# FFN stage: the order in which the opening weight tile's Strassen-style partial sums are read out of PSUM, and the semaphore counts that go with it

A Trainium2 kernel in raw Bass, reviewed for correctness before it was run.

## The reference

~~~python
import jax, jax.numpy as jnp
from jax import lax
import numpy as np
D_MODEL = 1024
BATCH = 1
SEQ = 1024
DEPTH = 1
DEC_BATCH = 8
DEC_SEQ = 8
PAST_LEN = 2048
PAGE_SIZE = 128
HEAD_DIM = 64
MIX_WIDTH = D_MODEL
RET_HEADS = MIX_WIDTH // 2 // HEAD_DIM
SWA_HEADS = MIX_WIDTH // 2 // HEAD_DIM
SWA_KV_HEADS = 2
SWA_GROUP = SWA_HEADS // SWA_KV_HEADS
WINDOW = 128
SWA_BLOCK = WINDOW
RET_CHUNK = 128
D_FF = ((8 * D_MODEL // 3 + 127) // 128) * 128
RET_W = RET_HEADS * HEAD_DIM
SWA_W = SWA_HEADS * HEAD_DIM
KV_W = SWA_KV_HEADS * HEAD_DIM
IN_COLS = 4 * RET_W + SWA_W + 2 * KV_W
LN_EPS = 1e-5
GN_EPS = 1e-5
DN_ALPHA = (2.0 * DEPTH) ** 0.25
DN_BETA = (8.0 * DEPTH) ** -0.25
kernel_name = "hymba_retention_swa_sink_macaron_deepnorm_step"
def _layer_norm(x, g, b):
    xf = x.astype(jnp.float32)
    mu = jnp.mean(xf, axis=-1, keepdims=True)
    var = jnp.mean(jnp.square(xf - mu), axis=-1, keepdims=True)
    return ((xf - mu) * lax.rsqrt(var + LN_EPS) * g.astype(jnp.float32) + b.astype(jnp.float32)).astype(x.dtype)
def _swiglu(x, w_gate, w_up, w_down):
    return (jax.nn.silu(x @ w_gate) * (x @ w_up)) @ w_down
def _project_in(h, w_in):
    B, S = h.shape[:2]
    proj = h @ w_in
    cuts = [RET_W, 2 * RET_W, 3 * RET_W, 4 * RET_W, 4 * RET_W + SWA_W, 4 * RET_W + SWA_W + KV_W]
    rq, rk, rv, rg, sq, sk, sv = jnp.split(proj, cuts, axis=-1)
    heads = lambda t, n: t.reshape(B, S, n, HEAD_DIM)
    return (heads(rq, RET_HEADS), heads(rk, RET_HEADS), heads(rv, RET_HEADS), rg,
            heads(sq, SWA_HEADS), heads(sk, SWA_KV_HEADS), heads(sv, SWA_KV_HEADS))
def _retention(q, k, v, s0, chunk):
    B, S = q.shape[:2]
    nc = S // chunk
    shp = (B, nc, chunk, RET_HEADS, HEAD_DIM)
    qf = q.astype(jnp.float32).reshape(shp)
    kf = (k.astype(jnp.float32) * HEAD_DIM ** -0.5).reshape(shp)
    vf = v.astype(jnp.float32).reshape(shp)
    log_g = jnp.log1p(-jnp.exp2(-5.0 - jnp.arange(RET_HEADS, dtype=jnp.float32)))
    idx = jnp.arange(chunk, dtype=jnp.float32)
    diff = idx[:, None] - idx[None, :]
    causal = diff >= 0
    dmask = jnp.where(causal[None], jnp.exp(jnp.where(causal, diff, 0.0)[None] * log_g[:, None, None]), 0.0)
    scores = jnp.einsum('bnihd,bnjhd->bnhij', qf, kf) * dmask
    intra = jnp.einsum('bnhij,bnjhe->bnihe', scores, vf)
    k_w = jnp.exp((chunk - 1.0 - idx)[:, None] * log_g[None, :])
    kv = jnp.einsum('bnjhd,bnjhe->nbhde', kf * k_w[:, :, None], vf)
    g_c = jnp.exp(chunk * log_g)[None, :, None, None]
    def step(s, kv_n):
        return g_c * s + kv_n, s
    s_final, s_start = lax.scan(step, s0, kv)
    q_w = jnp.exp((idx + 1.0)[:, None] * log_g[None, :])
    inter = jnp.einsum('bnihd,nbhde->bnihe', qf * q_w[:, :, None], s_start)
    return (intra + inter).reshape(B, S, RET_HEADS, HEAD_DIM), s_final
def _head_group_norm(o, gain):
    mu = jnp.mean(o, axis=-1, keepdims=True)
    var = jnp.mean(jnp.square(o - mu), axis=-1, keepdims=True)
    y = (o - mu) * lax.rsqrt(var + GN_EPS)
    return y.reshape(o.shape[:2] + (RET_W,)) * gain.astype(jnp.float32)
def _sink_attention(q, k, v, dist, valid, sinks):
    qg = q.astype(jnp.float32).reshape(q.shape[:-2] + (SWA_KV_HEADS, SWA_GROUP, HEAD_DIM))
    s = jnp.einsum('...qngd,...knd->...ngqk', qg, k.astype(jnp.float32)) * HEAD_DIM ** -0.5
    slopes = jnp.exp2(-8.0 / SWA_HEADS * jnp.arange(1, SWA_HEADS + 1, dtype=jnp.float32))
    s = s - slopes.reshape(SWA_KV_HEADS, SWA_GROUP, 1, 1) * dist
    s = jnp.where(valid, s, -jnp.inf)
    sink = sinks.astype(jnp.float32).reshape(SWA_KV_HEADS, SWA_GROUP, 1)
    m = jnp.maximum(jnp.max(s, axis=-1), sink)
    p = jnp.exp(s - m[..., None])
    denom = jnp.sum(p, axis=-1) + jnp.exp(sink - m)
    o = jnp.einsum('...ngqk,...knd->...qngd', p / denom[..., None], v.astype(jnp.float32))
    return o.reshape(q.shape[:-2] + (SWA_HEADS, HEAD_DIM))
def _swa_prompt(q, k, v, sinks):
    B, S = q.shape[:2]
    nb = S // SWA_BLOCK
    qb = q.reshape(B, nb, SWA_BLOCK, SWA_HEADS, HEAD_DIM)
    kb = k.reshape(B, nb, SWA_BLOCK, SWA_KV_HEADS, HEAD_DIM)
    vb = v.reshape(B, nb, SWA_BLOCK, SWA_KV_HEADS, HEAD_DIM)
    shift = lambda t: jnp.concatenate([jnp.zeros_like(t[:, :1]), t[:, :-1]], axis=1)
    kk = jnp.concatenate([shift(kb), kb], axis=2)
    vv = jnp.concatenate([shift(vb), vb], axis=2)
    i = jnp.arange(SWA_BLOCK)
    j = jnp.arange(2 * SWA_BLOCK)
    dist = i[:, None] + SWA_BLOCK - j[None, :]
    within = (dist >= 0) & (dist <= WINDOW)
    has_prev = jnp.arange(nb) > 0
    valid = within[None] & (has_prev[:, None, None] | (j >= SWA_BLOCK)[None, None, :])
    o = _sink_attention(qb, kk, vv, dist.astype(jnp.float32), valid[:, None, None], sinks)
    return o.reshape(B, S, SWA_HEADS, HEAD_DIM)
def _swa_sample(q, k, v, k_buf, v_buf, sinks):
    T = q.shape[1]
    kk = jnp.concatenate([k_buf.astype(k.dtype), k], axis=1)
    vv = jnp.concatenate([v_buf.astype(v.dtype), v], axis=1)
    i = jnp.arange(T)
    j = jnp.arange(WINDOW + T)
    dist = i[:, None] + WINDOW - j[None, :]
    valid = (dist >= 0) & (dist <= WINDOW)
    o = _sink_attention(q, kk, vv, dist.astype(jnp.float32), valid, sinks)
    return o, kk[:, T:], vv[:, T:]
def _mixer(h, w_in, w_out, gn_w, sinks, ret_state=None, k_buf=None, v_buf=None):
    B, S = h.shape[:2]
    rq, rk, rv, rg, sq, sk, sv = _project_in(h, w_in)
    if ret_state is None:
        s0 = jnp.zeros((B, RET_HEADS, HEAD_DIM, HEAD_DIM), jnp.float32)
        o_ret, s_new = _retention(rq, rk, rv, s0, RET_CHUNK)
        o_swa = _swa_prompt(sq, sk, sv, sinks)
        new_k, new_v = sk[:, -WINDOW:], sv[:, -WINDOW:]
    else:
        o_ret, s_new = _retention(rq, rk, rv, ret_state.astype(jnp.float32), S)
        o_swa, new_k, new_v = _swa_sample(sq, sk, sv, k_buf, v_buf, sinks)
    y_ret = jax.nn.silu(rg.astype(jnp.float32)) * _head_group_norm(o_ret, gn_w)
    merged = jnp.concatenate([y_ret, o_swa.reshape(B, S, SWA_W)], axis=-1).astype(h.dtype)
    return merged @ w_out, s_new.astype(h.dtype), new_k, new_v
def _decoder_layer(x, ln_g, ln_b, w_in, gn_w, sinks, w_out, f1g, f1u, f1d, f2g, f2u, f2d,
                   ret_state=None, k_buf=None, v_buf=None):
    x = _layer_norm(DN_ALPHA * x + 0.5 * _swiglu(x, f1g, f1u, f1d), ln_g[0], ln_b[0])
    m, s_new, new_k, new_v = _mixer(x, w_in, w_out, gn_w, sinks, ret_state, k_buf, v_buf)
    x = _layer_norm(DN_ALPHA * x + m, ln_g[1], ln_b[1])
    x = _layer_norm(DN_ALPHA * x + 0.5 * _swiglu(x, f2g, f2u, f2d), ln_g[2], ln_b[2])
    return x, s_new, new_k, new_v
def setup_inputs(seed: int = 0) -> dict:
    key = jax.random.key(seed)
    ks = jax.random.split(key, 18)
    n = lambda i, shape: jax.random.normal(ks[i], shape, jnp.float32)
    return {
        "x_prompt": n(0, (BATCH, SEQ, D_MODEL)),
        "x_sample": n(1, (DEC_BATCH, DEC_SEQ, D_MODEL)),
        "state_ret": 0.5 * n(2, (DEPTH, DEC_BATCH, RET_HEADS, HEAD_DIM, HEAD_DIM)),
        "cache_swa_k": n(3, (DEPTH, DEC_BATCH, WINDOW, SWA_KV_HEADS, HEAD_DIM)),
        "cache_swa_v": n(4, (DEPTH, DEC_BATCH, WINDOW, SWA_KV_HEADS, HEAD_DIM)),
        "ln_gain": 1.0 + 0.02 * n(5, (DEPTH, 3, D_MODEL)),
        "ln_bias": 0.02 * n(6, (DEPTH, 3, D_MODEL)),
        "w_in": n(7, (DEPTH, D_MODEL, IN_COLS)) * D_MODEL ** -0.5,
        "ret_gn_w": 1.0 + 0.02 * n(8, (DEPTH, RET_W)),
        "swa_sinks": 0.5 * n(9, (DEPTH, SWA_HEADS)),
        "w_out": n(10, (DEPTH, MIX_WIDTH, D_MODEL)) * (MIX_WIDTH ** -0.5 * DN_BETA),
        "ffn1_gate": n(11, (DEPTH, D_MODEL, D_FF)) * D_MODEL ** -0.5,
        "ffn1_up": n(12, (DEPTH, D_MODEL, D_FF)) * D_MODEL ** -0.5,
        "ffn1_down": n(13, (DEPTH, D_FF, D_MODEL)) * (D_FF ** -0.5 * DN_BETA),
        "ffn2_gate": n(14, (DEPTH, D_MODEL, D_FF)) * D_MODEL ** -0.5,
        "ffn2_up": n(15, (DEPTH, D_MODEL, D_FF)) * D_MODEL ** -0.5,
        "ffn2_down": n(16, (DEPTH, D_FF, D_MODEL)) * (D_FF ** -0.5 * DN_BETA),
    }
def reference(x_prompt, x_sample, state_ret, cache_swa_k, cache_swa_v, ln_gain, ln_bias, w_in,
              ret_gn_w, swa_sinks, w_out, ffn1_gate, ffn1_up, ffn1_down, ffn2_gate, ffn2_up, ffn2_down):
    yp, ys = x_prompt, x_sample
    sp_list, kp_list, vp_list, ss_list, ks_list, vs_list = [], [], [], [], [], []
    for l in range(DEPTH):
        params = (ln_gain[l], ln_bias[l], w_in[l], ret_gn_w[l], swa_sinks[l], w_out[l],
                  ffn1_gate[l], ffn1_up[l], ffn1_down[l], ffn2_gate[l], ffn2_up[l], ffn2_down[l])
        yp, sp, kp, vp = _decoder_layer(yp, *params)
        ys, s_s, k_s, v_s = _decoder_layer(ys, *params, ret_state=state_ret[l],
                                           k_buf=cache_swa_k[l], v_buf=cache_swa_v[l])
        sp_list.append(sp); kp_list.append(kp); vp_list.append(vp)
        ss_list.append(s_s); ks_list.append(k_s); vs_list.append(v_s)
    state_ret_prompt = jnp.stack(sp_list, axis=0)
    cache_swa_k_prompt = jnp.stack(kp_list, axis=0)
    cache_swa_v_prompt = jnp.stack(vp_list, axis=0)
    state_ret_sample = jnp.stack(ss_list, axis=0)
    cache_swa_k_sample = jnp.stack(ks_list, axis=0)
    cache_swa_v_sample = jnp.stack(vs_list, axis=0)
    return (yp, ys, state_ret_prompt, cache_swa_k_prompt, cache_swa_v_prompt,
            state_ret_sample, cache_swa_k_sample, cache_swa_v_sample)
_drawn_inputs = setup_inputs
def setup_inputs(seed=0):
    import zlib
    import numpy as np
    out = dict(_drawn_inputs(seed))
    spreads = {}
    factors = {'ret_gn_w': 8.0, 'swa_sinks': 7.676}
    for name, (base, spread) in spreads.items():
        noise = np.random.default_rng([zlib.crc32(name.encode()), seed]).standard_normal(out[name].shape)
        drawn = base * np.exp(spread * noise) if base else spread * noise
        out[name] = __import__('jax').numpy.asarray(drawn.astype(out[name].dtype))
    for name, factor in factors.items():
        out[name] = (out[name] * factor).astype(out[name].dtype)
    return out
~~~

## The kernel before

This version passed the check below.

Parts that the change does not touch are left out, as marked.

~~~python
from contextlib import ExitStack
import numpy as np
import concourse.bass as bass
from concourse import mybir
F32 = mybir.dt.float32
F32R = mybir.dt.float32r
ACT = mybir.ActivationFunctionType
ALU = mybir.AluOpType
AX = mybir.AxisListType
P = 128
D_MODEL = 1024
D_FF = 2816
KT = D_MODEL // P
FT = D_FF // P
SEQ = 1024
DEC_BATCH, DEC_SEQ = 8, 8
DEC = DEC_BATCH * DEC_SEQ
TOK = SEQ + DEC
HEADS, HD = 8, 64
PAIRS = HEADS // 2
KVH = 2
GROUP = HEADS // KVH
WINDOW = 128
BLOCKS = SEQ // P
EPS = 1e-5
ALPHA = 2.0 ** 0.25
QSCALE = HD ** -0.5
MASKED = -1e30
CHUNKS = [(0, 362), (362, 726), (726, TOK)]
CW = max(b - a for a, b in CHUNKS)
RET, SWA = 0, 1
# ... lines 32 to 108 left out
FFN_CHUNKS = [(0, 384), (384, 768), (768, TOK)]
BLOCK = 384
HALF_K = KT // 2
HALF = 512
FOUR = 4
DOWN_TILES = 20
ROUNDS = DOWN_TILES // FOUR
SETS = DOWN_TILES // 2
PRODUCTS = {"P1": ("A11", "B11"), "P2": ("A12", "B21"), "P5": ("S1", "T1"), "P3": ("S4", "B22"), "P6": ("S2", "T2"),
            "P7": ("S3", "T3"), "P4": ("A22", "T4")}
H_SUMS_AT = {"S1": 0, "S2": HALF, "S3": 2 * HALF, "S4": 3 * HALF}
H_SUMS = 4 * HALF + DEC
D_SUMS_AT = {"T1": (0, 0), "T3": (0, HALF), "T4": (1, 0), "T2": (1, HALF)}
class FfnBuffers:
    def __init__(self, nc, tag, at, xh, xl, x_raw, extra_at):
# ... lines 124 to 143 left out
        self.b12_lo = put("b12_lo", at["sums0"] + 4 * HALF_K * BLOCK, [P, HALF_K, BLOCK], F32R)
        self.h_full = put("h_full", at["h_full"], [P, 2, TOK])
        self.p1, self.u2, self.u3, self.up0, self.up1, self.g1 = (
            put(f"part{n}", at["parts"] + 4 * BLOCK * n, [P, BLOCK]) for n in range(6))
        self.h_sums = put("h_sums", at["pair_sums"], [P, H_SUMS])
# ... lines 149 to 162 left out
        self.last_d_raw, self.last_d_lo = m.put_raw_and_low(tag + "last_d", [P, 2, 2 * HALF])
        m = Layout(nc, at["h_full"])
        self.last_h_hi = m.put(tag + "last_h_hi", [P, 2, SEQ], F32R)
        self.last_d_hi = m.put(tag + "last_d_hi", [P, 2, 2 * HALF], F32R)
def load_stage(core, buffers, x_in, small_in, small, eps, eps_twice):
    sem = lambda n: core.semaphore("load_" + n)
# ... lines 169 to 171 left out
    LOW_K, HIGH_K = slice(0, HALF_K), slice(HALF_K, KT)
    C0, C1, C2 = (slice(a, b) for a, b in FFN_CHUNKS)
    lead_loaded = [sem(f"lead_loaded{h}") for h in range(2)]
    second_loaded, last_loaded = sem("second_loaded"), sem("last_loaded")
    small_loaded, filled, summed = map(sem, ("small_loaded", "filled", "summed"))
    hi_done, lo_done = sem("hi_done"), sem("lo_done")
    def sync_lead(sp, h):
        k = (LOW_K, HIGH_K)[h]
        sp.dma_start(lead[:, k, :], x_in[:, k, C0]).then_inc(lead_loaded[h], 16)
    def sync_second(sp):
        sp.dma_start(x_raw[:, :, C1], x_in[:, :, C1]).then_inc(second_loaded, 16)
# ... lines 183 to 191 left out
    def scalar_lead(act, h):
        k = (LOW_K, HIGH_K)[h]
        act.wait_ge(lead_loaded[h], 16)
        act.activation(xh[:, k, C0], lead[:, k, :], ACT.Copy).then_inc(hi_done, 1)
    def scalar_second(act):
        act.wait_ge(second_loaded, 16)
# ... lines 198 to 211 left out
    def vector_lead(dve, h):
        k = (LOW_K, HIGH_K)[h]
        dve.wait_ge(hi_done, h + 1)
        dve.tensor_tensor(xl[:, k, C0], lead[:, k, :], xh[:, k, C0].bitcast(F32), ALU.subtract).then_inc(lo_done, 1)
    def vector_second(dve):
        b12, b22 = x_raw[:, LOW_K, C1], x_raw[:, HIGH_K, C1]
# ... lines 218 to 260 left out
def ffn_stage(core, tag, buffers, w_in, h_rows, h_sums_rows, d_sums_rows, rows_in, fold, acc, wait_high, wait_x, norm,
              room=None, banks_free=None, first_norm=None, prefetch=None, earlier=None):
    GATE, UP, DOWN = range(3)
    ADD, SUB = ALU.add, ALU.subtract
    C0, C1, C2 = (slice(a, b) for a, b in FFN_CHUNKS)
    b_ = buffers
    used = {}
    def sem(n):
        used[n] = earlier.used[n] if earlier else core.semaphore("ffn_" + n)
        return used[n]
    xh, xl, h_full = b_.xh, b_.xl, b_.h_full
    staged = [[sem(f"staged{s}{j}") for j in range(2)] for s in range(2)]
    gu_hi, gu_lo, sums_done = sem("gu_hi"), sem("gu_lo"), sem("sums_done")
    gu_done, silu_done = sem("gu_done"), sem("silu_done")
    parts_done, h_done = sem("parts_done"), sem("h_done")
    h_stored = [sem(f"h_stored{s}") for s in range(2)]
    h_sums_stored, d_sums_stored, d_pair_in = sem("h_sums_stored"), sem("d_sums_stored"), sem("d_pair_in")
# ... lines 278 to 284 left out
    STEADY = ("P1", "P6", "P7", "P2", "P4", "P5", "G2", "P3", "U2")
    DIRECT = {"G0": 1, "U0": 3, "G1": 4, "U1": 6, "G2": 7, "U2": 9}
    DIRECT_BANK = {"G0": 0, "U0": 2, "G1": 1, "U1": 3, "G2": 4, "U2": 5}
    OPENING = ("P1", "P2", "G2", "U2", "P6", "P7", "P5", "P4", "P3")
    BANK = {"P1": 0, "P2": 0, "P6": 1, "P7": 2, "P4": 2, "P5": 3, "P3": 3, "G2": 4, "U2": 5}
    MORE = ("P2", "P4", "P3")
    S_AT = {"P6": 0, "P7": 1, "P5": 2, "P3": 3}
    PER_TILE, SILUS, PARTS = len(STEADY), 4, 5
    ALL = PER_TILE * FT
    def multiplied(f, name):
        if isinstance(f, int) and f == 0:
            return gu_done, DIRECT[name]
        order = OPENING if isinstance(f, int) and f == 1 else STEADY
        return gu_done, PER_TILE * f + order.index(name) + 1
    def parted(f, n):
        return parts_done, PARTS * (f - 1) + n
    Q_ORDER = ("P1", "P6", "P2", "P7", "D0", "P5", "P4", "P3", "D1")
    FIRST_OF = {"P1": 0, "P6": 4, "P2": 8, "P7": 12, "D0": 16, "P5": 17, "P4": 21, "P3": 25, "D1": 29}
    PREPARED_FIRST = ("P1", "P2", "P6", "P7", "P5", "P4", "P3")
    PREPARED = ("P6", "P1", "P2", "P5", "P4", "P7", "P3")
    PER_ROUND = 30
    LAST_FROM = PER_ROUND * ROUNDS
    SUMS, PAIR_SUMS = 4, 5
    MERGED = PAIR_SUMS * SETS
    TOTALS = [(staged[0] + staged[1] + h_stored, 16 * (FT // 2)), ([gu_hi, gu_lo], 4 * FT), ([sums_done], 4 * FT - 4),
              ([gu_done], ALL), ([silu_done], SILUS * FT), ([parts_done], PARTS * (FT - 1)), ([h_done], 3 * FT),
              ([h_sums_stored, d_sums_stored, d_pair_in], 16 * SETS), (list(operands_in.values()), 32 * ROUNDS),
              ([dec_in], 48 * ROUNDS), ([last_in], 32), ([rows_loaded[0]], 48), ([rows_loaded[1]], 32),
# ... lines 313 to 324 left out
    def weights_of(f, j, n=1):
        if isinstance(f, int):
            return w_in[f, :, j, :]
        return w_in[bass.ds(f, 1), :, j, :].rearrange("a p n -> (a p) n")
    def gate_raw(f, s):
        return b_.gate0 if isinstance(f, int) and f == 0 else b_.w_raw[s][GATE]
    def downed(q, name, t=None):
        n = FIRST_OF[name] + (t if t is not None else 0 if name in ("D0", "D1") else 3)
# ... lines 333 to 340 left out
    def store_tile(sp, f, s):
        sp.wait_ge(*past(h_done, 3 * f + 3))
        to = h_rows[f, :, :] if isinstance(f, int) else h_rows[bass.ds(f, 1), :, :].rearrange("a p n -> (a p) n")
        sp.dma_start(to, h_full[:, s, :]).then_inc(h_stored[s], 16)
    def load_down_pair(sp, q):
        if not isinstance(q, int) or q > 1:
            sp.wait_ge(*past(d_sums_stored, 16 * q - 16))
        rows = w_in[2 * q - 2:2 * q, :, DOWN, :] if isinstance(q, int) else w_in[bass.ds(2 * q - 2, 2), :, DOWN, :]
        sp.dma_start(b_.d_sums[:, :, :], rows.rearrange("f p n -> p f n")).then_inc(d_pair_in, 16)
    def one_pair(rows, q):
        return rows[q - 1, :, :] if isinstance(q, int) else rows[bass.ds(q - 1, 1), :, :].rearrange("a p n -> (a p) n")
    def store_h_sums(sp, q):
        sp.wait_ge(*past(left_sums, PAIR_SUMS * q))
# ... lines 354 to 390 left out
    def sync(sp):
        def step(f, s, q):
            sp.wait_ge(*past(gu_done, PER_TILE * f))
            load_tile(sp, f + 1, 1 - s)
            store_tile(sp, f - 1, 1 - s)
            if isinstance(f, int) and f == 1:
                return
            if s == 0:
# ... lines 399 to 420 left out
        load_operand(sp, 0, "T2")
        sp.wait_ge(*past(*multiplied(FT - 1, "P5")))
        load_rows(sp, 0, 0)
        load_rows(sp, 4, 1)
# ... lines 425 to 455 left out
    def round_tile(act, f, s, j, use):
        act.wait_ge(*past(staged[s][j], 16 * (use + 1)))
        act.activation(flat(b_.w_hi[s][j]), flat(gate_raw(f, s) if j == GATE else b_.w_raw[s][UP]), ACT.Copy)\
           .then_inc(gu_hi, 2 if isinstance(f, int) and f == 0 else 1)
    def round_sums(act, f, s):
        act.wait_ge(*past(sums_done, 4 * f))
        for n in (0, 2):
            copy(act, b_.s_hi[s][:, n:n + 2, :, :], b_.s_raw[s][:, n:n + 2, :, :], gu_hi)
    def copy_p1(act, f):
        act.wait_ge(*past(*multiplied(f, "P1")))
        if not isinstance(f, int) or f > 1:
            act.wait_ge(*past(*parted(f, -4)))
        copy(act, b_.p1[:, :], core.banks[0][:, 0:BLOCK], silu_done)
    def silu_first(act, f, s, use=0):
        act.wait_ge(*past(*multiplied(f, "P2")))
        if not isinstance(f, int) or f >= 2:
            act.wait_ge(*past(h_stored[s], 16 * use))
            if s == 0:
                act.wait_ge(*past(left_sums, PAIR_SUMS * use))
        act.activation(h_full[:, s, C0], core.banks[0][:, 0:BLOCK], ACT.Silu).then_inc(silu_done, 1)
    def silu_direct(act, f, s):
        act.wait_ge(*past(*multiplied(f, "G2")))
        act.activation(h_full[:, s, C2], core.banks[4][:, 0:TOK - 2 * BLOCK], ACT.Silu).then_inc(silu_done, 1)
    def silu_second(act, f, s):
        act.wait_ge(*past(*parted(f, 5)))
        act.activation(h_full[:, s, C1], b_.g1[:, :], ACT.Silu).then_inc(silu_done, 1)
    def scalar_early(act, j):
        round_tile(act, 0, 0, j, 0)
    def first_silu(act, c):
        act.wait_ge(*past(*multiplied(0, f"G{c}")))
        a, b = FFN_CHUNKS[c]
        act.activation(h_full[:, 0, a:b], core.banks[DIRECT_BANK[f"G{c}"]][:, 0:b - a], ACT.Silu)\
           .then_inc(silu_done, 1 if c else 2)
    def second_weights(act):
        round_tile(act, 1, 1, GATE, 0)
# ... lines 491 to 550 left out
    def split_tile(pool, f, s, j):
        direct = isinstance(f, int) and f == 0
        pool.wait_ge(*past(gu_hi, 2 * j + 2 if direct else 4 * f + j + 1))
        if not direct:
# ... lines 555 to 615 left out
    def direct(pe, name, within=None):
        j, c = "GU".index(name[0]), int(name[1])
        out = core.banks[DIRECT_BANK[name]][:, 0:FFN_CHUNKS[c][1] - FFN_CHUNKS[c][0]]
        x_hi, x_lo = ([t[:, k, FFN_CHUNKS[c][0]:FFN_CHUNKS[c][1]] for k in range(KT)] for t in (xh, xl))
# ... lines 620 to 625 left out
        for k in range(KT):
            pe.matmul(out, b_.w_lo[0][j][:, k, :], x_hi[k], start=False, stop=False)
        if within:
            within(pe)
        for k in range(KT):
            wait_x(pe, name, k)
            mm = pe.matmul(out, b_.w_hi[0][j][:, k, :], x_lo[k], start=False, stop=k == KT - 1)
        mm.then_inc(gu_done, 1 if j == GATE else 2)
    def product(pe, f, s, name):
        hi, lo = operands(s, name)
        x_hi, x_lo = tokens(name)
        n = x_hi[0].shape[-1]
        out = core.banks[BANK[name]][:, 0:n]
        first, last = name not in MORE, len(hi) - 1
        for k in range(len(hi)):
            pe.matmul(out, hi[k], x_hi[k], start=first and k == 0, stop=False, skip_group_check=not first)
            pe.matmul(out, hi[k], x_lo[k], start=False, stop=False, skip_group_check=not first)
            mm = pe.matmul(out, lo[k], x_hi[k], start=False, stop=k == last, skip_group_check=not first)
        mm.then_inc(gu_done, 1)
    def operands(s, name):
        if name in S_AT:
            return tuple([t[:, S_AT[name], k, :] for k in range(HALF_K)] for t in (b_.s_hi[s], b_.s_lo[s]))
        j = UP if name in ("P4", "U2") else GATE
        ks = {"P1": range(HALF_K), "P2": range(HALF_K, KT), "P4": range(HALF_K, KT)}.get(name, range(KT))
        return tuple([t[s][j][:, k, :] for k in ks] for t in (b_.w_hi, b_.w_lo))
    def tokens(name):
        if name in ("P5", "P6", "P4"):
            n = ("P5", "P6", "P4").index(name)
            return tuple([t[n][:, k, :] for k in range(HALF_K)] for t in (b_.extra_hi, b_.extra_lo))
        k0, k1, c = {"P1": (0, HALF_K, C0), "P2": (HALF_K, KT, C0), "P7": (0, HALF_K, C1), "P3": (HALF_K, KT, C1),
                     "G2": (0, KT, C2), "U2": (0, KT, C2)}[name]
        return tuple([t[:, k, c] for k in range(k0, k1)] for t in (xh, xl))
    def tensor(pe, before={}, within={}):
        STEADY_LO = {"P1": 1, "P2": 1, "G2": 1, "P6": 2, "P7": 2, "P4": 3, "U2": 3, "P5": 4, "P3": 4}
        OPENING_LO = {"P1": 1, "P2": 1, "G2": 1, "U2": 2, "P4": 2, "P6": 3, "P7": 3, "P5": 4, "P3": 4}
        def ready(f, name):
            opening = isinstance(f, int) and f == 1
            if name == "P2":
                pe.wait_ge(*past(silu_done, SILUS * f + 1))
            elif name == "P4":
                pe.wait_ge(*past(*parted(f, 2)))
            elif name == "P3":
                pe.wait_ge(*past(*parted(f, 4)))
            elif opening:
                pe.wait_ge(*past(*{"P1": (silu_done, 2), "P6": (silu_done, 3), "G2": (silu_done, 4), "P7": (h_done, 1),
                                   "P5": (h_done, 2), "U2": (h_done, 3)}[name]))
            else:
                pe.wait_ge(*past(*{"P1": (silu_done, SILUS * f - 2), "P6": parted(f, -4), "P7": parted(f, -2),
                                   "P5": parted(f, 0), "G2": (silu_done, SILUS * f - 1), "U2": (h_done, 3 * f)}[name]))
            pe.wait_ge(*past(gu_lo, 4 * f + (OPENING_LO if opening else STEADY_LO)[name]))
        def step(f, s, q):
            for name in STEADY:
                ready(f, name)
                product(pe, f, s, name)
        if banks_free:
            pe.wait_ge(*banks_free)
        for name in DIRECT:
            if name in before:
                before[name](pe)
            pe.wait_ge(*past(gu_hi, 2 if name[0] == "G" else 4))
            direct(pe, name, within.get(name))
        for name in OPENING:
            if name in ("P6", "P7", "P5", "P4"):
                wait_x(pe, name, 0)
            ready(1, name)
            product(pe, 1, 1, name)
        pairs(pe, step)
        step(FT - 2, 0, 0)
        step(FT - 1, 1, 0)
        for q in range(ROUNDS):
            for name in Q_ORDER:
                if name in ("D0", "D1"):
                    decode(pe, q, name)
                else:
                    group(pe, q, name)
        def turn(p):
            norm.turn(pe, p)
        for p in range(TOKEN_TILES):
            last_down(pe, p)
            if 2 <= p <= 7:
                turn(p - 2)
    def bank_set(q, name):
        return (("P1", "P6", "P2", "P7", "P5", "P4", "P3").index(name) + q) % 2
    def down_bank(q, name, t):
        if name in ("D0", "D1"):
            return core.banks[4 * bank_set(q, "P2" if name == "D0" else "P4") + 3]
        return core.banks[4 * bank_set(q, name) + t]
    def bank_free(pe, q, name, t):
        if name == "P1":
            if q:
                pe.wait_ge(*past(*(read_of(q - 1, "P4", t) if t < 3 else read_of(q - 1, "D1"))))
            else:
                pe.wait_ge(*past(*((silu_done, SILUS * FT - 2), parted(FT, -4), parted(FT, -2), parted(FT, 0))[t]))
        elif name == "P6":
            if q:
                pe.wait_ge(*past(*read_of(q - 1, "P3", t)))
            elif t < 2:
                pe.wait_ge(*past(*((silu_done, SILUS * FT - 1), (h_done, 3 * FT))[t]))
        elif name in ("D0", "D1"):
            pe.wait_ge(*past(*read_of(q, {"D0": "P2", "D1": "P4"}[name], 3)))
# ... lines 726 to 771 left out
                    high, low = b_.last_h_hi[:, g, P * t:P * t + P], b_.last_h_lo[:, g, P * t:P * t + P]
                pe.matmul(out[:, :], high, w_h, start=g == 0, stop=False)
                if t == BLOCKS and g == 0:
                    pe.matmul(out[0:DEC, :], fold[:, :], acc[:, BLOCKS, d], start=False, stop=False)
                pe.matmul(out[:, :], low, w_h, start=False, stop=False)
                mm = pe.matmul(out[:, :], high, w_l, start=False, stop=g == 1)
            mm.then_inc(down_done, 1)
    def sum_tile(dve, f, s, use):
        for j in range(2):
            dve.wait_ge(*past(staged[s][j], 16 * (use + 1)))
        gate, up, to = gate_raw(f, s), b_.w_raw[s][UP], b_.s_raw[s]
        a11, a12, a21, a22 = (w[:, k:k + HALF_K, :] for w in (gate, up) for k in (0, HALF_K))
        s1, s2, s3, s4 = (to[:, S_AT[n], :, :] for n in ("P5", "P6", "P7", "P3"))
        dve.tensor_tensor(s1, a21, a22, ADD).then_inc(sums_done, 1)
        dve.tensor_tensor(s3, a11, a21, SUB).then_inc(sums_done, 1)
        dve.wait_ge(*past(sums_done, 4 * f - 3))
        dve.tensor_tensor(s2, s1, a11, SUB).then_inc(sums_done, 1)
        dve.wait_ge(*past(sums_done, 4 * f - 1))
        dve.tensor_tensor(s4, a12, s2, SUB).then_inc(sums_done, 1)
    def first_multiply(dve, c):
        a, b = FFN_CHUNKS[c]
        dve.wait_ge(*past(silu_done, c + 2))
        dve.wait_ge(*past(*multiplied(0, f"U{c}")))
        dve.tensor_tensor(h_full[:, 0, a:b], core.banks[DIRECT_BANK[f"U{c}"]][:, 0:b - a], h_full[:, 0, a:b],
                          ALU.mult).then_inc(h_done, 1)
    def first_sums(dve):
        sum_tile(dve, 1, 1, 0)
    def vector(dve):
        bank = lambda name: core.banks[BANK[name]][:, 0:BLOCK]
        def step(f, s, q, more=True):
            if s == 0:
                pair_sums(dve, q)
            dve.wait_ge(*past(silu_done, SILUS * f + 1))
            dve.wait_ge(*past(*multiplied(f, "P6")))
            dve.tensor_tensor(b_.u2[:, :], bank("P6"), b_.p1[:, :], ADD).then_inc(parts_done, 1)
            dve.wait_ge(*past(*multiplied(f, "P7")))
            dve.wait_ge(*past(*parted(f, 1)))
            dve.tensor_tensor(b_.u3[:, :], bank("P7"), b_.u2[:, :], ADD).then_inc(parts_done, 1)
            if more:
                sum_tile(dve, f + 1, 1 - s, q + s)
            else:
                low_left(dve, 0, "P1")
            dve.wait_ge(*past(*multiplied(f, "P4")))
            dve.tensor_tensor(b_.up0[:, :], bank("P4"), b_.u2[:, :], ADD).then_inc(parts_done, 1)
            dve.wait_ge(*past(silu_done, SILUS * f + 2))
            dve.wait_ge(*past(*parted(f, 3)))
            dve.tensor_tensor(h_full[:, s, C0], h_full[:, s, C0], b_.up0[:, :], ALU.mult).then_inc(h_done, 1)
            dve.wait_ge(*past(*multiplied(f, "P5")))
            dve.tensor_tensor(b_.up1[:, :], bank("P5"), b_.u3[:, :], ADD).then_inc(parts_done, 1)
            dve.wait_ge(*past(*multiplied(f, "P3")))
            dve.wait_ge(*past(silu_done, SILUS * f))
            dve.tensor_tensor(b_.g1[:, :], bank("P3"), b_.u2[:, :], ADD).then_inc(parts_done, 1)
            if not more:
                low_left(dve, 0, "P2")
            dve.wait_ge(*past(silu_done, SILUS * f + 4))
            dve.tensor_tensor(h_full[:, s, C1], h_full[:, s, C1], b_.up1[:, :], ALU.mult).then_inc(h_done, 1)
            dve.wait_ge(*past(*multiplied(f, "U2")))
            dve.tensor_tensor(h_full[:, s, C2], core.banks[BANK["U2"]][:, 0:TOK - 2 * BLOCK], h_full[:, s, C2],
                              ALU.mult).then_inc(h_done, 1)
        step(1, 1, 0)
        step(2, 0, 1)
        step(3, 1, 1)
        pairs(dve, step, 2)
        step(FT - 2, 0, FT // 2 - 1)
        step(FT - 1, 1, 0, more=False)
        down_vector(dve)
    def pair_sums(dve, q):
        (a11, a21), (a12, a22) = ((h_full[:, s, 0:HALF], h_full[:, s, HALF:SEQ]) for s in range(2))
        s1, s2, s3, s4 = (b_.h_sums[:, c:c + HALF] for c in H_SUMS_AT.values())
        dve.wait_ge(*past(h_done, 6 * q))
        if not isinstance(q, int) or q > 1:
            dve.wait_ge(*past(h_sums_stored, 16 * q - 16))
        dve.tensor_tensor(s1, a21, a22, ADD).then_inc(left_sums, 1)
        dve.tensor_tensor(s3, a21, a11, SUB).then_inc(left_sums, 1)
        dve.wait_ge(*past(left_sums, PAIR_SUMS * q - 4))
        dve.tensor_tensor(s2, s1, a11, SUB).then_inc(left_sums, 1)
        dve.tensor_tensor(b_.h_sums[:, 4 * HALF:H_SUMS], h_full[:, 0, SEQ:TOK], h_full[:, 1, SEQ:TOK], ADD).then_inc(left_sums, 1)
        dve.wait_ge(*past(left_sums, PAIR_SUMS * q - 2))
        dve.tensor_tensor(s4, a12, s2, SUB).then_inc(left_sums, 1)
    def low_left(dve, q, product):
        name = PRODUCTS[product][0]
        dve.wait_ge(*past(left_hi, prepared(q, product)))
        dve.tensor_tensor(b_.lo[name][:, :, :], b_.raw[name][:, :, :], b_.hi[name][:, :, :].bitcast(F32), SUB)\
           .then_inc(left_lo, 1)
    def decode_low(dve, q):
        dve.wait_ge(*past(dec_hi, q + 1))
        dve.tensor_tensor(b_.packs[:, :, DEC:2 * DEC], b_.dec_raw[:, :, :], b_.packs[:, :, 0:DEC].bitcast(F32), SUB)\
           .then_inc(dec_lo, 1)
    def read(dve, q, name):
        scale = q == 0 and name not in ("P1", "P6", "P5")
        for t in range(1 if name in ("D0", "D1") else 4):
# ... lines 863 to 875 left out
            elif scale:
                x = dve.scalar_tensor_tensor(to, to, 2 * ALPHA, ps, ALU.mult, ADD)
            else:
                x = dve.tensor_tensor(to, to, ps, ADD)
            x.then_inc(semaphore, 1)
    def merge(dve, tile, half):
        d = slice(HALF * half, HALF * half + HALF)
        for t in range(4):
            dve.tensor_tensor(acc[:, tile + t, d], acc[:, tile + t, d], b_.shared[:, t, :], ADD).then_inc(left_sums, 1)
    def down_vector(dve):
        dve.wait_ge(*past(*multiplied(FT - 1, "P5")))
        dve.memset(acc[DEC:P, BLOCKS, :], 0.0).then_inc(dec_lo, 1)
        low_left(dve, 0, "P6")
# ... lines 889 to 954 left out
    def norm_tile(dve, p):
        t = ORDER[p]
        for half in range(2):
# ... lines 958 to 961 left out
            if t == BLOCKS:
                dve.tensor_scalar(acc[0:DEC, t, d], ps[0:DEC, :], 1.0, 0.0, ALU.mult, ALU.add,
                                  accum_out=norm.row_sum(p, half)).then_inc(down_free, 1)
            else:
                dve.scalar_tensor_tensor(acc[:, t, d], ps[:, :], 1.0, acc[:, t, d], ALU.mult, ALU.add,
                                         accum_out=norm.row_sum(p, half)).then_inc(down_free, 1)
        norm.mean(dve, p, past(down_free, LAST_FROM + 2 * p + 2))
# ... lines 969 to 980 left out
TOKEN_TILES = BLOCKS + 1
class Norm:
    def __init__(self, core, tag, eps, acc, rows, stats, squares, ident, turn_ps, xh=None, xl=None, keep=None,
# ... lines 984 to 989 left out
        sem = lambda n: core.semaphore(tag + n)
# ... lines 991 to 1019 left out
    def mean(self, dve, p, summed):
        r = self.part(p)
        dve.wait_ge(*summed)
        dve.tensor_scalar(self.stats[r, p, 2:3], self.row_sum(p, 0), self.row_sum(p, 1), -1.0 / D_MODEL,
                          ALU.add, ALU.mult).then_inc(self.averaged, 1)
    def deviation(self, act, p):
        r = self.part(p)
        act.wait_ge(*self.past(self.averaged, p + 1))
        act.activation(self.squares[r, :], self.tile(p), ACT.Square, bias=self.stats[r, p, 2:3],
                       accum_out=self.stats[r, p, 3:4]).then_inc(self.squared, 1)
        act.wait_ge(*self.past(self.squared, p + 1))
        if p < TOKEN_TILES - 1:
            act.activation(self.tile(p), self.tile(p), ACT.Identity, bias=self.stats[r, p, 2:3]).then_inc(self.centred, 1)
# ... lines 1033 to 1039 left out
    def gain(self, pool, p):
# ... lines 1041 to 1043 left out
        pool.tensor_tensor(self.tile(p), self.tile(p), self.rows[self.part(p), 0, :], ALU.mult).then_inc(self.gained, 1)
    def centre_and_gain(self, dve):
# ... lines 1046 to 1049 left out
        dve.scalar_tensor_tensor(self.tile(p), self.tile(p), self.stats[r, p, 2:3], self.rows[r, 0, :],
                                 ALU.add, ALU.mult).then_inc(self.averaged, 1)
    def invert(self, dve, p):
        r = self.part(p)
        dve.wait_ge(*self.past(self.deviated, p + 1))
        dve.reciprocal(self.stats[r, p, 5:6], self.stats[r, p, 4:5]).then_inc(self.inverted, 1)
    def shift(self, dve, p):
# ... lines 1057 to 1064 left out
        dve.scalar_tensor_tensor(self.tile(p), self.tile(p), self.stats[r, p, 5:6], self.rows[r, 1, :],
                                 ALU.mult, ALU.add).then_inc(self.affine, 1)
    def turn(self, pe, p):
        if self.xh is None:
# ... lines 1069 to 1073 left out
        for k in range(KT):
            mm = pe.transpose(self.turn_ps[:, P * k:P * k + r.stop], self.tile(p)[:, P * k:P * k + P], self.ident[r, r])
# ... lines 1076 to 1157 left out
    def keep(self, sp, p):
        sp.wait_ge(*self.past(self.affine, p + 1))
        sp.dma_start(self.kept_at[self.order[p], self.part(p), :], self.tile(p)).then_inc(self.kept(p)[0], 16)
# ... lines 1161 to 1163 left out
    def store(self, sp):
        for p in range(TOKEN_TILES):
            a, b = tile_tokens(self.order[p])
            sp.wait_ge(*self.past(self.affine, p + 1))
            sp.dma_start(self.y_out[a:b, :], self.tile(p)).then_inc(self.stored, 16)
        sp.wait_ge(self.stored, 16 * TOKEN_TILES)
TILES_OF_CHUNK = (3, 6, TOKEN_TILES)
ORDER = (0, 1, 2, 3, 4, 5, BLOCKS, 6, 7)
# ... lines 1172 to 1177 left out
TURN_BATCHES = [(0, 3), (3, 6), (6, 9)]
def tile_tokens(n):
    return (P * n, P * n + P) if n < BLOCKS else (SEQ, TOK)
class RetentionPrefetch:
    def __init__(self, core, at, w_in):
# ... lines 1183 to 1187 left out
        self.staged = [core.semaphore(f"rp_staged{j}") for j in range(2)]
        self.hi_done, self.lo_done = core.semaphore("rp_hi_done"), core.semaphore("rp_lo_done")
# ... lines 1190 to 1201 left out
def retention_projection_stage(core, at, prefetch, w_in, w_small, xh, xl, ident, q_t, k_t, gate_t, k_tok, v_tok,
# ... lines 1203 to 1214 left out
    Q, K, V, GATE = range(4)
    TILES = 4 * PAIRS
    FIRST = [(0, Q), (0, K), (1, Q), (1, K), (0, V), (0, GATE), (1, V), (1, GATE), (2, Q), (2, K), (2, V), (2, GATE)]
    sem = lambda n: core.semaphore(tag + n)
# ... lines 1219 to 1319 left out
    def tensor(pe):
# ... lines 1321 to 1331 left out
        def turn(t, src, j):
            pe.wait_ge(proj_free, 4 + (len(FIRST) if isinstance(t, int) else 12 * t + 3 * j + 3))
            for n, (u0, u1) in enumerate(TURN_BATCHES):
                pe.wait_ge(turn_free, 6 * t + 3 * (j - K) + n + 1)
# ... lines 1336 to 1358 left out
    def vector(dve):
        dve.sem_inc(turn_free, 3)
        dve.wait_ge(zeroed, 2)
        def step(t):
            for j in (K, V):
                for n, (u0, u1) in enumerate(TURN_BATCHES):
                    dve.wait_ge(turned, 6 + 6 * t + 3 * (j - K) + n + 1)
                    heads = bass.ds(t * P, P)
                    for u in range(u0, u1):
# ... lines 1368 to 1371 left out
                        else:
                            decay = (k_decay if u < BLOCKS else k_decay_dec)[0:rows, bass.ds(2 * t, 2)]
                            i = dve.tensor_tensor(
                                k_tok[0:rows, u, heads].rearrange("p (h n) -> p h n", h=2),
                                ps.rearrange("p (h n) -> p h n", h=2),
                                decay.unsqueeze(2).to_broadcast([rows, 2, HD]), ALU.mult)
                    i.then_inc(turn_free, 1)
        with dve.Fori(0, PAIRS) as t:
# ... lines 1380 to 1384 left out
def retention_stage(core, at, tables_at, tables_room, ready, tables, g_chunk, g_dec, state_in, q_t, k_t, k_tok, v_tok, state_out,
# ... lines 1386 to 1400 left out
    LAST = BLOCKS
    sem = lambda n: core.semaphore(tag + n)
# ... lines 1403 to 1432 left out
    def gpsimd(pool):
        wait_ready(pool)
        pool.wait_ge(decay_in, 16)
        for n in range(LAST + 1):
# ... lines 1437 to 1442 left out
            pool.tensor_tensor(q_dec[n % 2][:, :, 0:w], q_t[:, :, a:b], decay[:, :, :],
                               ALU.mult).then_inc(q_ready, 1)
            if n >= 1:
                hd = n - 1
                pool.tensor_tensor(
                    v_own[:, hd, :, :],
                    v_tok[0:DEC, LAST, HD * hd:HD * hd + HD].unsqueeze(1).to_broadcast([DEC, DEC_BATCH, HD]),
                    own[0:DEC, :].unsqueeze(2).to_broadcast([DEC, DEC_BATCH, HD]),
                    ALU.mult).then_inc(owned, 1)
    def tensor(pe):
        def scores(n):
# ... lines 1454 to 1525 left out
    def vector(dve):
# ... lines 1527 to 1530 left out
        def mask_scores(n):
            w = tokens(n)[2]
            for h in range(2):
# ... lines 1534 to 1537 left out
                dve.tensor_tensor(probs[n % 2][0:w, h, 0:w * PAIRS], score_ps[n % 2][h][0:w, 0:w * PAIRS],
                                  table, ALU.mult).then_inc(masked, 1)
        for n in range(LAST):
            mask_scores(n)
# ... lines 1542 to 1593 left out
class ProjectionOrder:
    def __init__(self, core):
# ... lines 1596 to 1600 left out
        sem = lambda n: core.semaphore("gp_" + n)
# ... lines 1602 to 1606 left out
def group_norm_and_projection_stage(core, at, at_small, at_first, at_weights, at_last, eps, gn_w, o_t, gate_t, mix_hi, mix_lo,
                                    w_in, xh, xl, ident, q_t, k_t, v_tok, retention, order, attention):
    tag = "gp_"
    K, V = 0, 1
    TILES = PAIRS + 2
    N = len(CHUNKS)
    UNITS, STEPS, PAIRED = order.units, order.steps, order.paired_from
    TURN_V_STEP = 12
# ... lines 1615 to 1638 left out
    SUM, NEG, SSQ, STD, INV = range(5)
    sem = lambda n: core.semaphore(tag + n)
# ... lines 1641 to 1648 left out
    def buffer(n):
        return 4 if n == 0 else n % 2 if n < TILES - 2 else 2 + n % 2
    def bank(j):
        return ps[j % 4] if j < STEPS - 2 else ps[2 + j % 2]
    def source(n):
# ... lines 1654 to 1668 left out
    def tensor(pe):
# ... lines 1670 to 1685 left out
        def project(j):
# ... lines 1687 to 1692 left out
            elif j >= len(ps):
                pe.wait_ge(proj_free, j - len(ps) + 1)
            project_tile(pe, bank(j), w_hi[buffer(n)], w_lo[buffer(n)], xh, xl, a, b).then_inc(proj_done, 1)
        def turn_values():
            pe.wait_ge(proj_free, N * (V + 1))
# ... lines 1698 to 1733 left out
    def vector(dve):
        def centre(u):
# ... lines 1736 to 1741 left out
            dve.wait_ge(averaged, 2 * u + 1)
            dve.tensor_scalar(st[0:w, NEG, :], st[0:w, SUM, :], -1.0 / HD, None, ALU.mult).then_inc(averaged, 1)
            dve.wait_ge(averaged, 2 * u + 2)
            dve.tensor_tensor(rows[u % 3][0:w, :, :], x, st[0:w, NEG, :].unsqueeze(2).to_broadcast([w, HEADS, HD]),
# ... lines 1746 to 1787 left out
    def scalar(act):
# ... lines 1789 to 1799 left out
        def evacuate(j):
# ... lines 1801 to 1803 left out
            out = k_t[:, a:b] if n == K else v_turn[:, a:b] if n == V else q_t[:, n - 2, a:b]
            act.activation(out, bank(j)[:, 0:b - a], ACT.Copy).then_inc(proj_free, 1)
        def high(u):
            a, b = tile_tokens(u)
# ... lines 1808 to 1837 left out
    def gpsimd(pool):
        def normalise(u):
# ... lines 1840 to 1842 left out
            pool.tensor_tensor(x, x, st[0:w, INV, :].unsqueeze(2).to_broadcast([w, HEADS, HD]),
                               ALU.mult).then_inc(normed, 1)
        def low(u):
            a, b = tile_tokens(u)
# ... lines 1847 to 1865 left out
class OutWeights:
    def __init__(self, core, at, w_out):
# ... lines 1868 to 1872 left out
        self.staged = [core.semaphore(f"ow_staged{k}") for k in range(KT // 2)]
        self.hi_done = core.semaphore("ow_hi_done")
        self.even_lo_done, self.odd_lo_done = core.semaphore("ow_even_lo_done"), core.semaphore("ow_odd_lo_done")
# ... lines 1876 to 1888 left out
def attention_and_projection_stage(core, at, at_caches, tables, projected, sinks, sinks_dec, caches, q_rows, q_t, k_t,
# ... lines 1890 to 1892 left out
    SLOTS = 4
# ... lines 1894 to 1896 left out
    TOP, NEG, SUM, SINK, DEN, INV = range(6)
# ... lines 1898 to 1903 left out
    ITEMS = [(n, h) for n in range(BLOCKS + 1) for h in range(KVH)]
    LAST = len(ITEMS)
    KEYS = P + DEC
    UNITS, LAG = 2 * TOKEN_TILES, 6
    BETWEEN = LAST - LAG
    ROUNDED_AT = {1: (0, 1), 2: (2, 3), 3: (4, 5), 4: (6, 7)}
    ROWS_OF = {0: 0, 1: 0, 2: 0, 3: 0, 4: 1, 5: 1, 6: 2, 7: 3, 8: 4}
    sem = lambda n: core.semaphore(tag + n)
# ... lines 1912 to 2096 left out
    def vector(dve):
# ... lines 2098 to 2118 left out
        def top(i):
# ... lines 2120 to 2126 left out
            dve.tensor_tensor(per_group(i, SINK), sinks_of(i), per_group(i, TOP), ALU.subtract)
            dve.tensor_scalar(per_group(i, NEG), per_group(i, TOP), -1.0, None, ALU.mult).then_inc(negated, 1)
        def denominator(i):
            dve.wait_ge(sink_exped, i + 1)
# ... lines 2131 to 2150 left out
        def add_unit(n):
# ... lines 2152 to 2157 left out
            dve.scalar_tensor_tensor(acc[r, t, d], acc[r, t, d], ALPHA, ps[r, :],
                                     ALU.mult, ALU.add, accum_out=norm.row_sum(t, half)).then_inc(proj_free, 1)
            if half:
                norm.mean(dve, t, (proj_free, n + 1))
# ... lines 2162 to 2263 left out
    def gpsimd(pool):
# ... lines 2265 to 2270 left out
        for i in range(LAST):
# ... lines 2272 to 2277 left out
            pool.tensor_tensor(s, s, per_group(i, INV).unsqueeze(2).to_broadcast([P, groups, k1 - k0]),
                               ALU.mult).then_inc(normed, 1)
            for k in ROUNDED_AT.get(i - SLOTS, ()):
                if k % 2:
# ... lines 2282 to 2293 left out
SMALL = {}
# ... lines 2295 to 2299 left out
SMALL_W = SMALL["fold"].stop
def decoder_layer_kernel(nc, i, o):
    with ExitStack() as ctx:
        core = Core(
            nc=nc, semaphore=lambda name: ctx.enter_context(nc.semaphore(name)),
            psum=ctx.enter_context(nc.psum_tensor("bank", [P, 8 * 512], F32)))
        decoder_layer(core, i, o)
def decoder_layer(core, i, o):
# ... lines 2308 to 2319 left out
    kept = nc.dram_tensor("kept_rows", (TOKEN_TILES, P, D_MODEL), F32, kind="Internal").ap()
# ... lines 2321 to 2366 left out
    h_rows = [nc.dram_tensor(f"h_rows{n}", (FT, P, TOK), F32, kind="Internal").ap() for n in range(2)]
    h_sums_rows, d_sums_rows = ([nc.dram_tensor(f"{name}{n}", (SETS, P, size), F32, kind="Internal").ap() for n in range(2)]
                                for name, size in (("h_sums_rows", H_SUMS), ("d_sums_rows", 4 * HALF)))
    kept2 = nc.dram_tensor("kept_rows2", (TOKEN_TILES, P, D_MODEL), F32, kind="Internal").ap()
# ... lines 2371 to 2399 left out
    def wait_high2(pe, name, k):
        if name[0] == "G" and k == 0:
            pe.wait_ge(*norm2.past(norm2.lo_done, TILES_OF_CHUNK[int(name[1])]))
        if name == "G1" and k == 0:
            pe.wait_ge(norm2.second_hi, 1)
# ... lines 2405 to 2595 left out
def kernel(x_prompt, x_sample, state_ret, cache_swa_k, cache_swa_v, ln_gain, ln_bias, w_in, ret_gn_w,
# ... lines 2597 to 2610 left out
    R = HEADS * HD
# ... lines 2612 to 2648 left out
    i = {n: nc.dram_tensor(n + "_in", a.shape, F32, kind="ExternalInput").ap() for n, a in ins.items()}
    o = {n: nc.dram_tensor(n + "_out", s, F32, kind="ExternalOutput").ap() for n, s in outs.items()}
# ... lines 2651 to 2667 left out
~~~

## The change

Tile 1 multiplies its products in the `OPENING` order, where P5 comes before P4, while the vector engine read P4's bank first and so held back P3, which accumulates on P5's bank. The change makes the vector engine take `up1` from P5 before `up0` from P4 on that tile, so that this read runs while P4 is still being multiplied. P3 can then start one partial sum earlier, and its wait drops from the fourth to the third. All other tiles keep their order.

~~~diff
--- before.py
+++ after.py
@@ -664,9 +664,9 @@
                 pe.wait_ge(*past(silu_done, SILUS * f + 1))
             elif name == "P4":
                 pe.wait_ge(*past(*parted(f, 2)))
             elif name == "P3":
-                pe.wait_ge(*past(*parted(f, 4)))
+                pe.wait_ge(*past(*parted(f, 3 if opening else 4)))
             elif opening:
                 pe.wait_ge(*past(*{"P1": (silu_done, 2), "P6": (silu_done, 3), "G2": (silu_done, 4), "P7": (h_done, 1),
                                    "P5": (h_done, 2), "U2": (h_done, 3)}[name]))
             else:
@@ -810,15 +810,25 @@
             if more:
                 sum_tile(dve, f + 1, 1 - s, q + s)
             else:
                 low_left(dve, 0, "P1")
-            dve.wait_ge(*past(*multiplied(f, "P4")))
-            dve.tensor_tensor(b_.up0[:, :], bank("P4"), b_.u2[:, :], ADD).then_inc(parts_done, 1)
-            dve.wait_ge(*past(silu_done, SILUS * f + 2))
-            dve.wait_ge(*past(*parted(f, 3)))
-            dve.tensor_tensor(h_full[:, s, C0], h_full[:, s, C0], b_.up0[:, :], ALU.mult).then_inc(h_done, 1)
-            dve.wait_ge(*past(*multiplied(f, "P5")))
-            dve.tensor_tensor(b_.up1[:, :], bank("P5"), b_.u3[:, :], ADD).then_inc(parts_done, 1)
+            if isinstance(f, int) and f == 1:
+                dve.wait_ge(*past(*parted(f, 2)))
+                dve.wait_ge(*past(*multiplied(f, "P5")))
+                dve.tensor_tensor(b_.up1[:, :], bank("P5"), b_.u3[:, :], ADD).then_inc(parts_done, 1)
+                dve.wait_ge(*past(*multiplied(f, "P4")))
+                dve.tensor_tensor(b_.up0[:, :], bank("P4"), b_.u2[:, :], ADD).then_inc(parts_done, 1)
+                dve.wait_ge(*past(silu_done, SILUS * f + 2))
+                dve.wait_ge(*past(*parted(f, 4)))
+                dve.tensor_tensor(h_full[:, s, C0], h_full[:, s, C0], b_.up0[:, :], ALU.mult).then_inc(h_done, 1)
+            else:
+                dve.wait_ge(*past(*multiplied(f, "P4")))
+                dve.tensor_tensor(b_.up0[:, :], bank("P4"), b_.u2[:, :], ADD).then_inc(parts_done, 1)
+                dve.wait_ge(*past(silu_done, SILUS * f + 2))
+                dve.wait_ge(*past(*parted(f, 3)))
+                dve.tensor_tensor(h_full[:, s, C0], h_full[:, s, C0], b_.up0[:, :], ALU.mult).then_inc(h_done, 1)
+                dve.wait_ge(*past(*multiplied(f, "P5")))
+                dve.tensor_tensor(b_.up1[:, :], bank("P5"), b_.u3[:, :], ADD).then_inc(parts_done, 1)
             dve.wait_ge(*past(*multiplied(f, "P3")))
             dve.wait_ge(*past(silu_done, SILUS * f))
             dve.tensor_tensor(b_.g1[:, :], bank("P3"), b_.u2[:, :], ADD).then_inc(parts_done, 1)
             if not more:
~~~

## The check

The check is the build for the chip, then a run in the instruction-level simulator with its race detector on. The run must end, and the outputs must be finite and agree with the reference within bounds. The ways it can end:

A. it passes
B. a data race: two accesses to the same memory (SBUF, PSUM or DRAM) that nothing orders, a PSUM bank conflict among them
C. a semaphore race: a wait that different increments can meet, or an increment or clear that is not ordered with a wait and can change what the wait sees
D. deadlock or hang: instructions wait on each other for ever, whether the build finds the cycle, the simulator stops, or the run times out
E. NaN or inf turns up in an output or on the way
F. wrong values: finite, but they differ from the reference by more than the check allows
G. a read of memory that was never written or still holds another tile's data, or an access out of bounds
H. the build refuses the kernel: no space, an operand or instruction that the hardware rules do not allow, or a check of the builder such as low-precision accumulation
I. the chip stops the program with an error

## The review, before the run

**What the change does to the counts.** `parted(f, n)` is `parts_done >= 5*(f-1)+n`. On tile 1 the old order was u2=1, u3=2, up0=3, up1=4, g1=5. The new order is u2=1, u3=2, up1=3, up0=4, g1=5. The total stays five, so `TOTALS` and every `parted(f, 5)` or `parted(f, 0)` keep their meaning. Each wait that names the third or fourth increment of tile 1 must be checked again.

**Waits inside tile 1.**
- P4 accumulates on P7 in bank 2 and waits for `parted(f, 2)`. That is u3, the reader of P7. Safe.
- P3 accumulates on P5 in bank 3 and now waits for 3, which is up1. Safe. `opening` is assigned at the top of `ready`.
- up1 reads u3 behind the new `parted(f, 2)` wait. Safe.
- The C0 multiply reads up0 behind `parted(f, 4)`, now up0's number. Safe.
- `silu_second` waits for `parted(1, 5)`, still g1. Safe.
- Deadlock: the vector engine waits for P5 (`gu_done` 16), P4 (17) and P3 (18), in the tensor engine's own order. P4 needs count 2 and P3 needs count 3, both earlier in the vector stream. There is no cycle.
- `h_done` keeps its order (C0, C1, C2), so `store_tile` and `pair_sums` are unaffected.
- `isinstance(f, int) and f == 1` is false for loop registers and for tiles 2 and 3, so their order is unchanged.

**Waits in tile 2 that look back at tile 1.**
- `copy_p1` and P6 use `parted(2, -4)`, count 1, which is u2. Safe.
- P5 uses `parted(2, 0)`, count 5, which is g1. Safe.
- P7 uses `"P7": parted(f, -2)`, which is 5-2 = 3. P7 opens bank 2 with `start=True`. The last reader of bank 2 in tile 1 is up0, through `bank("P4")`. Count 3 used to be up0, but now it is up1, and up0 is count 4. This wait was not moved.

**Does anything else order up0(1) before P7(2)?**
- Before the change, P3(1) waited for count 4, which covered up0 as well. It now waits for 3, so that cover is gone.
- P1(2) waits for `silu_done` 6, the opening tile's `silu_first`, which depends on P2 only.
- P6(2) waits for count 1.
- P2(2), P4(2) and P5(2) come after P7(2) in `STEADY`.
- P6(2) and P7(2) also wait for `gu_lo` 10, the low half of tile 2's first sums. Those come from `sum_tile(dve, 2, ...)`, which runs before up1 and up0 of tile 1, so this carries no order by itself.
- The one possible rescue is the scalar engine. If it rounded tile 2's sums only after `silu_second(1)`, `gu_lo` 10 would imply count 5. Those lines are not shown. The sums are ready before P4 and P3 finish, and P6(2) follows P1(2) directly. Rounding after `silu_second` would stall the tensor engine, so rounding before it is the likely order.

Without that rescue, a vector read of bank 2 and a tensor write of the same bank have no path between them. The Trainium skill's PSUM page asks for a semaphore between engines that use one bank and quadrant. In time, P3(1), P1(2) and P6(2) lie between P4(1) and P7(2), so the values would probably be right. A race detector that follows semaphores would still report the pair. P7 at f = 2 needs `parted(2, -1)`.

**Other risks.** Shapes, operands and banks are unchanged. The sums are the same with the same operands, so numerics do not move. No new memory is read before it is written: u2, u3, P5 and P4 are all complete at their reads.

**Least trusted place:** the unchanged `"P7": parted(f, -2)` in `ready` when f is 2.

Chances: A 17%, B 76%, C 2%, D 2%, E 0.5%, F 1.5%, G 0.5%, H 0.3%, I 0.2%.

Forecast: B

## The result

The version failed with a data race.

~~~text
PsumBankConflict: PSUM bank conflict (core 0): PE WRITE(bank) and the earlier DVE READ(bank) both use PSUM bank 2, partitions 0-31, and nothing orders them: the earlier instruction is DVE instruction #28 and engine PE is only synchronized with DVE instructions through #27. Two engines may not access one 2048-byte PSUM bank within the same 32-partition quadrant at the same time, reads included and whether or not their bytes overlap (here partitions 0-127 on DVE and 0-127 on PE): the bank is one single-ported RAM per partition and the hardware does not arbitrate. On trn2 the NEFF runs to completion and NRT reports TRAINIUM_NC_ERROR_TYPE_PSUM_COLLISION (NRT_EXEC_COMPLETED_WITH_ERR, code 1004), a colliding read can return corrupted data and a colliding Activation or DVE write is mostly dropped; measured for every pairing of a PE write, an Activation read or write and a DVE read or write in one block, clean across quadrants and across banks. Order the two with a semaphore wait, or put them on different banks. (neuron-cc's scheduler fences such pairs, in a pass concourse does not run; Tile serializes the accesses to each PSUM bank.)
Prior Instruction I-3197 : DVE TensorTensor wait:S[ffn_gu_done]>=17 out=[dt.float32@f1_part3_98_set:[[384, 128], [1, 384]]] in=[dt.float32@bank_set+1024:[[4096, 128], [1, 384]], dt.float32@f1_part1_96_set:[[384, 128], [1, 384]]] op=AluOpType.add  update:S[ffn_parts_done]++1
Current Instruction I-6541 :  PE Matmult wait:S[ffn_gu_lo]>=R[PE_tmp_6522] out=[dt.float32@bank_set+1024:[[4096, 128], [1, 384]]] in=[dt.float32r@x_hi_49_set+384:[[8704, 128], [1, 384]], dt.float32r@f1_s_hi0_81_set+512:[[2048, 128], [1, 128]]] start_tensor_calc=True stop_tensor_calc=False tile_size=(128, 128) tile_position=(0, 0) 
~~~

## The repair

A later version passed the same check. Against the failing version:

~~~diff
--- before.py
+++ after.py
@@ -664,19 +664,19 @@
                 pe.wait_ge(*past(silu_done, SILUS * f + 1))
             elif name == "P4":
                 pe.wait_ge(*past(*parted(f, 2)))
             elif name == "P3":
                 pe.wait_ge(*past(*parted(f, 3 if opening else 4)))
             elif opening:
                 pe.wait_ge(*past(*{"P1": (silu_done, 2), "P6": (silu_done, 3), "G2": (silu_done, 4), "P7": (h_done, 1),
                                    "P5": (h_done, 2), "U2": (h_done, 3)}[name]))
             else:
-                pe.wait_ge(*past(*{"P1": (silu_done, SILUS * f - 2), "P6": parted(f, -4), "P7": parted(f, -2),
+                pe.wait_ge(*past(*{"P1": (silu_done, SILUS * f - 2), "P6": parted(f, -4), "P7": parted(f, -1),
                                    "P5": parted(f, 0), "G2": (silu_done, SILUS * f - 1), "U2": (h_done, 3 * f)}[name]))
             pe.wait_ge(*past(gu_lo, 4 * f + (OPENING_LO if opening else STEADY_LO)[name]))
         def step(f, s, q):
             for name in STEADY:
                 ready(f, name)
                 product(pe, f, s, name)
         if banks_free:
             pe.wait_ge(*banks_free)
         for name in DIRECT:
~~~

## Why

The fault is a wait that kept its number while the increment it stood for moved. On tile 1 the change swaps two reads, so the vector engine's counts on `parts_done` become u2 = 1, u3 = 2, up1 = 3, up0 = 4, g1 = 5. Before the change, up0 was 3 and up1 was 4.

`parted(f, n)` returns `PARTS * (f - 1) + n` with `PARTS` = 5. The tensor engine's entry `"P7": parted(f, -2)` gives 5 - 2 = 3 at f = 2. P7 opens bank 2 (`BANK` gives P7 and P4 the value 2), and bank 2's last reader in tile 1 is up0, through `bank("P4")`. Count 3 now means up1, which reads bank 3. So the wait can be met with up0 still to come.

Two edits removed the cover. The swap took the meaning out of P7's wait. The new `parted(f, 3 if opening else 4)` lowered P3's wait on tile 1, which would otherwise have held the tensor engine until count 4, one product before tile 2.

The message identifies both parties.
- The vector instruction waits for `ffn_gu_done` >= 17, reads `bank_set+1024` (1024 / 512 is bank 2) and `part1` (u2), and writes `part3` (up0). `multiplied(1, "P4")` is 9 + 7 + 1 = 17 in `OPENING`. `STEADY` would give 9f + 5, which is never 17. This is up0 of tile 1.
- The matmul writes bank 2 from `x_hi` at +384 (start of C1) and `s_hi0` at +512 (`S_AT["P7"]` = 1, times 4 × 128). This is P7's first matmul on set 0.
- Set 0 holds even tiles. At f = 4 the wait would be 15 - 2 = 13, beyond all of tile 1, so the trip is f = 2.

"Synchronized with DVE instructions through #27" while up0 is #28 fits a wait that ends at up1, the instruction just before it. The matmul also waits on `ffn_gu_lo`, and the tool still finds no order, so the rounding chain does not reach up0 either.

The repair changes one entry, `"P7": parted(f, -1)`. At f = 2 this is 4, up0's new number, so the read of bank 2 finishes before P7 writes. That is a real order and cures the race.

For f >= 3, the earlier tile still uses the old order and count 4 is up1. P3 of that tile already waited for 4 on the same engine, so the later wait adds nothing new and cannot close a cycle. The rest of the repair's diff is context. P3's lower wait and the swapped vector order remain and pass, so they are not faults in themselves.

The evidence does not settle whether the two accesses would overlap in time. The same code serves the second FFN call, but the run stopped at the `f1` buffers; whether that call would report the same pair is not run. Keeping P3's wait at 4 on tile 1 instead should also have removed the race, at the cost of the earlier start; that is not run.

## On a chip

It could do harm: the Trainium skill's PSUM page says a tensor-engine write that overlaps a vector read of the same bank and quadrant raises a collision error (1004) and that the read mostly gets wrong data. In program order P3 of tile 1 and P1 and P6 of tile 2 lie between P4 and the offending P7, so up0 would probably have finished by then. That is an inference from the code, and nothing shown measures it.

## The review in hindsight

The forecast was right and named the exact pair. The deciding step was to renumber the five increments of tile 1 and then look at tile 2's waits that reach back with negative offsets: "Count 3 used to be up0, but now it is up1, and up0 is count 4. This wait was not moved." It also saw that the old P3 wait had covered up0, and it proposed `parted(2, -1)`, which is the repair's number.

One link stayed a timing argument. The scalar rounding order was among the lines not printed, and the review judged it from the stall it would cause ("rounding before it is the likely order"). The tool confirmed that judgement, since P7's `ffn_gu_lo` wait gave no order after up0.

## What to carry to other kernels

When two increments of one counting semaphore swap places, list every wait that names either count or one between them, including waits in the next trip written with an offset into the previous one. A wait for a count does not by itself order any instruction of the incrementing engine after that increment, so check which instruction the number now stands for. Lowering another wait in the same change can remove the cover that hid a stale number. In PSUM, the opening matmul of a bank and quadrant must follow the last reader of that bank and quadrant from the previous tile.
